# A change to a kernel

A Trainium2 kernel in raw Bass. Each change is traced through the code before it is run; then its result is given, and at the end why.

## The inputs

From the reference program:

~~~python
D_MODEL = 1024
BATCH = 1
SEQ = 512
DEPTH = 2
GRID_W = 64
N_MIXERS = 2
NA_HEADS = 16
NA_HEAD_DIM = D_MODEL // NA_HEADS
NA_KH = 8
NA_KW = 16
DA_HEADS = 8
DA_HEAD_DIM = D_MODEL // (2 * DA_HEADS)
Q_BLOCK = 128
T5_BUCKETS = 32
T5_MAX_DIST = 128
D_FF = 2816
CONV_WIDTH = 3
PLE_DIM = 256
N_NORMS = 5
N_A_LAYERS = (DEPTH + 1) // 2
N_B_LAYERS = DEPTH // 2
EPS = 1e-6
DEPTH_2 = 1
CHUNK = 64
HEAD_DIM = 64
N_MIX_HEADS = D_MODEL // HEAD_DIM
MLA_HEADS = N_MIX_HEADS // 4
RWKV_HEADS = (N_MIX_HEADS - MLA_HEADS) // 2
GDN_HEADS = N_MIX_HEADS - MLA_HEADS - RWKV_HEADS
RWKV_WIDTH = RWKV_HEADS * HEAD_DIM
MLA_WIDTH = MLA_HEADS * HEAD_DIM
GDN_WIDTH = GDN_HEADS * HEAD_DIM
MIX_WIDTH = RWKV_WIDTH + MLA_WIDTH + GDN_WIDTH
RWKV_DECAY_LORA = 64
RWKV_ICLR_LORA = 64
RWKV_GATE_LORA = 128
RWKV_GN_EPS = 64e-5
MLA_NOPE_DIM = 64
MLA_ROPE_DIM = 32
MLA_QK_DIM = MLA_NOPE_DIM + MLA_ROPE_DIM
MLA_V_DIM = HEAD_DIM
MLA_Q_LORA = 256
MLA_KV_LORA = 128
ROPE_BASE = 10000.0
def setup_inputs(seed=0):
    out = dict(first_inputs(seed))
    for name, value in second_inputs(seed + 1).items():
        if name != "x":
            out[name + "_2"] = value
    return out
def setup_inputs(seed=0):
    import zlib
    import numpy as np
    out = dict(_drawn_inputs(seed))
    spreads = {}
    factors = {'t5_table': 3.665,
     'ffn_conv_b': 3.503,
     'rwkv_w2_2': 8.0,
     'rwkv_a0_2': 8.0,
     'rwkv_k_k_2': 2.976,
     'rwkv_k_a_2': 2.774,
     'rwkv_gn_g_2': 8.0,
     'rwkv_gn_b_2': 53.357,
     'mla_q_norm_g_2': 8.0,
     'mla_w_uq_2': 2.777,
     'mla_kv_norm_g_2': 8.0,
     'mla_q_qk_g_2': 8.0,
     'mla_k_qk_g_2': 8.0,
     'gdn_o_norm_g_2': 7.171,
     'ln_ffn_g_2': 4.636,
     'rwkv_r_k_2': 2.807}
    for name, (base, spread) in spreads.items():
        noise = np.random.default_rng([zlib.crc32(name.encode()), seed]).standard_normal(out[name].shape)
        drawn = base * np.exp(spread * noise) if base else spread * noise
        out[name] = jnp.asarray(drawn.astype(out[name].dtype))
    for name, factor in factors.items():
        out[name] = (out[name] * factor).astype(out[name].dtype)
    return out
~~~

## The kernel

This version passes the check below. Parts that the changes do not touch are left out, as marked.

~~~python
import math
from collections import namedtuple
from contextlib import ExitStack
import numpy as np
import concourse.bass as bass
from concourse import mybir
F32 = mybir.dt.float32
F32R = mybir.dt.float32r
I32 = mybir.dt.int32
ALU = mybir.AluOpType
ACT = mybir.ActivationFunctionType
AX = mybir.AxisListType
LN_EXP = "natural_log_exp_and_others"
P = 128
S = 512
TT = S // P
D = 1024
DT = D // P
GRID_W, GRID_H = 64, 8
NA_HEADS, NA_KH, NA_KW = 16, 8, 16
QC = 16
NB = GRID_W // QC
# ... lines 23 to 29 left out
FT = FF // P
PLE_T = 2
FF2_T = 32
# ... lines 33 to 40 left out
BLK = 8
RING = 4
SLOTS = 4
FIRST = 3
# ... lines 45 to 48 left out
PARAMS = {}
# ... lines 50 to 57 left out
        PARAMS[name] = at
# ... lines 59 to 129 left out
class Program:
    def __init__(self, nc, ctx, dram):
        self.nc, self.dram = nc, dram
        self.sb = lambda name, shape, dt=F32: ctx.enter_context(nc.sbuf_tensor(name, shape, dt))
        with ExitStack() as under:
            self.qk_hi = under.enter_context(nc.sbuf_tensor("qk_hi", [P, 4, S], F32R))
        self.X = self.sb("X", [P, DT, S])
        self.H = self.sb("H", [P, DT, S])
        self.rstd = self.sb("rstd", [P, S])
        self.ring = self.sb("ring", [P, RING, BLK * P])
        self.par = self.sb("par", [P, N_PARAMS])
        self.const = self.sb("const", [P, N_CONSTS])
        self.ring_full = [ctx.enter_context(nc.semaphore(f"ring_full{i}")) for i in range(RING)]
        self.chunk_split = ctx.enter_context(nc.semaphore("chunk_split"))
# ... lines 144 to 146 left out
        self.chunk_done = ctx.enter_context(nc.semaphore("chunk_done"))
        self.g = 0
    def c(self, name, rows=slice(0, P)):
        at, n = CONSTS[name]
        return self.const[rows, at:at + n]
    def p(self, name, j=0, rows=slice(0, P)):
        return self.par[rows, PARAMS[name] + j:PARAMS[name] + j + 1]
    def refill(self, sp, n, after=0):
        w = self.dram["weights"]
        g0 = self.g + after
# ... lines 157 to 167 left out
class Stage:
    def __init__(self, prog, name):
        self.k, self.name, self.sems = prog, name, {}
    def __enter__(self):
        self.ctx = ExitStack()
# ... lines 173 to 181 left out
    def sem(self, name):
        self.sems[name] = self.k.nc.alloc_semaphore(f"{self.name}_{name}")
        return self.sems[name]
    def sb(self, name, shape, dt=F32):
        return self.ctx.enter_context(self.k.nc.sbuf_tensor(f"{self.name}_{name}", shape, dt))
# ... lines 187 to 195 stand in the diff
            self.w_hi = st.sb("w_hi", [P, slots, BLK * P], F32R)
            self.w_lo = st.sb("w_lo", [P, slots, BLK * P], F32R)
            self.r_hi = st.sb("r_hi", [P, rhs_slots or rhs_tiles, S], F32R)
# ... lines 199 to 205 stand in the diff
        return self.r_lo[:, n, :] if n < self.rhs_slots else self.more[n - self.rhs_slots][1]
    def round_chunk(self, act, turn, c):
        k, g = self.k, self.g0 + c
        act.wait_ge(k.ring_full[g % RING], turn * 16 + 16 * (g // RING + 1))
        if c >= self.slots:
            act.wait_ge(k.chunk_done, turn * RING + (g - self.slots + 1))
        act.activation(self.w_hi[:, c % self.slots, :], k.ring[:, g % RING, :], ACT.Copy).then_inc(self.w_rounded, 1)
    def split_chunk(self, dve, turn, c):
        k, g = self.k, self.g0 + c
        dve.wait_ge(self.w_rounded, turn * RING + (c + 1 - self.done_ahead))
        dve.tensor_tensor(self.w_lo[:, c % self.slots, :], k.ring[:, g % RING, :], self.w_hi[:, c % self.slots, :].bitcast(F32),
                          ALU.subtract).then_inc(k.chunk_split, 1)
    def round_rhs(self, act, src, slot):
        act.activation(self.hi(slot), src, ACT.Copy).then_inc(self.rhs_rounded, 1)
    def split_rhs(self, dve, src, slot, ready):
        dve.wait_ge(self.rhs_rounded, ready)
        dve.tensor_tensor(self.lo(slot), src, self.hi(slot).bitcast(F32),
                          ALU.subtract).then_inc(self.rhs_split, 1)
    def multiply(self, pe, psum, c, block, rhs_slot, start, stop):
        cols = slice(block * P, block * P + P)
        hi, lo = self.w_hi[:, c % self.slots, cols], self.w_lo[:, c % self.slots, cols]
        pe.matmul(psum, hi, self.hi(rhs_slot), start=start, stop=False)
        pe.matmul(psum, hi, self.lo(rhs_slot), start=False, stop=False)
        return pe.matmul(psum, lo, self.hi(rhs_slot), start=False, stop=stop)
def linker(eng, sem):
    count = [0]
    def link(ins):
        ins.then_inc(sem, 1)
        count[0] += 1
        eng.wait_ge(sem, count[0])
    return link
def load_weights(k, sp, g):
    sp.dma_start(k.ring[:, g, :], k.dram["weights"][g, :, :]).then_inc(k.ring_full[g], 16)
def load_start(k, sp):
    load_weights(k, sp, 0)
    for j in range(DT):
# ... lines 242 to 306 stand in the diff
        with eng.Fori(0, full // step) as turn:
# ... lines 308 to 333 stand in the diff
        if c >= ahead:
            split(0, c + SLOTS)
    with eng.Fori(0, n // RING - 2) as turn:
        for c in range(RING, 2 * RING):
            step(turn, c)
# ... lines 339 to 344 left out
def down_steps(eng, n, rhs, split, more=0, between=None):
    loops = n // RING - 2
# ... lines 347 to 355 left out
    for c in range((loops + 1) * RING, n):
        if c + 2 < n:
            rhs(0, c + 2)
        if c + SLOTS < n + more:
            split(0, c + SLOTS)
# ... lines 361 to 532 stand in the diff
    def evacuation(st, bank, tile_done, bank_free):
        gate, conv, gelu, value = (k.H[:, 2 * n:2 * n + 2, :] for n in range(4))
        step, gelu_done, mid_done = (st.sem(f"ffn{layer}_{n}") for n in ("step", "gelu_done", "mid_done"))
        def begin(dve):
            dve.sem_inc(mid_done, 2)
            dve.sem_inc(step, 1)
        def vector(dve, turn, j):
# ... lines 540 to 543 left out
            if j % 2:
                dve.tensor_tensor(value[:, b, :], bank(j), k.rstd[:, :], ALU.mult).then_inc(bank_free, 1)
# ... lines 546 to 567 left out
        def mid_ready(act, turn, c):
            act.wait_ge(mid_done, turn * 4 + (c + 3))
# ... lines 570 to 577 left out
def neighborhood(k, st, sp_, banks, sb, rhs, out):
    KEYS = GRID_H * KC
    PAIRS = NA_HEADS // 2
# ... lines 581 to 584 left out
    bias = sb("bias", [P, 4, NB, KEYS])
# ... lines 586 to 589 left out
    acc = banks[:, 0:3, :]
# ... lines 591 to 599 left out
    g0 = k.g
# ... lines 601 to 680 left out
        for _ in range(5):
# ... lines 682 to 707 left out
        last = PAIRS - 1
# ... lines 709 to 714 left out
        chunk((2, last), middle=lambda: scores(last, 1))
# ... lines 716 to 733 left out
        def split(c):
            sp_.split_chunk(dve, 0, c)
# ... lines 736 to 815 left out
        last = PAIRS - 1
# ... lines 817 to 882 left out
        last = PAIRS - 1
# ... lines 884 to 911 left out
    sq, ms = k.H[:, 4:6, :], k.H[:, 6:8, :]
# ... lines 913 to 916 left out
    acc = banks[:, 0:3, :]
# ... lines 918 to 921 left out
     halved, mixed, turned, t_free, weighed, o_out, squared, summed, ms_out, rs_done, normed, out_rounded, out_split, x_kept, qk_rounded, qk_split) = (st.sem(f"da_{n}") for n in (
         "x_squared", "gathered", "x_summed", "lned", "rstd_done", "evacuated", "lam_loaded", "prep", "lam_exped", "scored", "added",
         "maxed", "exped", "inverted", "halved", "mixed", "turned", "t_free", "weighed", "o_out", "squared", "summed", "ms_out",
         "rs_done", "normed", "out_rounded", "out_split", "x_kept", "qk_rounded", "qk_split"))
    rel_loaded = [st.sem(f"da_rel_loaded{n}") for n in range(2)]
    g0 = k.g + at
    def bank(c):
        return o_ps if c == FIRST else acc[:, c % 3, :]
# ... lines 930 to 933 left out
        first = blocks_before(n - 1) // DT if n else 0
# ... lines 935 to 1065 left out
        def split(c):
            sp_.split_chunk(dve, 0, at + c)
# ... lines 1068 to 1232 left out
    def round_x(act, j):
        act.activation(sp_.hi(rhs[j]), k.X[:, j, :], ACT.Copy, scale=k.p("g10", j)).then_inc(sp_.rhs_rounded, 1)
    def square_x(act, j):
        act.activation(k.H[:, j, :], k.X[:, j, :], ACT.Square).then_inc(x_squared, 1)
    def lo_x(dve, j):
        dve.wait_ge(sp_.rhs_rounded, rhs_at + j + 1)
        dve.scalar_tensor_tensor(out=sp_.lo(rhs[j]), in0=k.X[:, j, :], scalar=k.p("g10", j), in1=sp_.hi(rhs[j]).bitcast(F32),
                                 op0=ALU.mult, op1=ALU.subtract).then_inc(sp_.rhs_split, 1)
    def gather_x(dve, j):
        dve.wait_ge(x_squared, 2 * j + 2)
        dve.tensor_tensor(k.H[:, 2 * j, :], k.H[:, 2 * j, :], k.H[:, 2 * j + 1, :], ALU.add).then_inc(gathered, 1)
# ... lines 1244 to 1246 left out
AHEAD = 2
IN_SLOTS = 3
# ... lines 1249 to 1257 left out
    mid = sb("mid", [P, FT, S])
    proj_a = sb("proj_a", [P, 4, S])
    proj_b = mid[:, 4:8, :]
    pre, gate, prod = mid[:, 8:10, :], mid[:, 10:12, :], mid[:, 12:14, :]
# ... lines 1262 to 1265 left out
    g0 = k.g
    down_bank = [4, 5, 6, 7, 0, 1, 2, 3]
# ... lines 1268 to 1274 left out
    def out(o):
        return banks[:, down_bank[o], :]
    def chunk_done(eng, c):
        eng.wait_ge(k.chunk_done, g0 + c + 1)
    def up_done(eng, turn, j):
        eng.wait_ge(k.chunk_done, turn * 4 + (g0 + UP + j + 1))
    def out_done(eng, o):
        if o < DT - 1:
            eng.wait_ge(s["tile_done"], o + 1)
        else:
            chunk_done(eng, PB - 1)
# ... lines 1286 to 1292 left out
    ev = ffn_in_out(k, layer, mid)(st, up_bank, up_done, s["bank_free"])
    def sync(sp, pt_free=None, buffers_free=None):
        if pt_free:
            pt_free(sp)
        sp.dma_start(pt[:, :, :], k.dram["pT"][layer].rearrange("(t p) s -> p t s", p=P)).then_inc(s["pt_loaded"], 16)
        att.sync(sp, buffers_free) if buffers_free else att.sync(sp)
        k.refill(sp, GATE + DT - WO + (AHEAD + 1 if layer else 0), WO)
# ... lines 1300 to 1331 left out
        def up(turn, j, free=True, between=None):
# ... lines 1333 to 1340 left out
        def down(turn, c, start=False, stop=False):
# ... lines 1342 to 1348 left out
                    mm.then_inc(s["tile_done"], 1)
# ... lines 1350 to 1367 left out
        up(0, 3, free=False, between=lambda: mean_square(7, 1))
        up(0, 4, free=False)
        up(0, 5, free=False)
# ... lines 1371 to 1377 left out
        loops = (FT - 1) // RING - 1
# ... lines 1379 to 1523 left out
                    dve.tensor_tensor(k.X[:, j, :], k.X[:, j, :], m[:, j, :], ALU.add).then_inc(s["added"], 1)
# ... lines 1525 to 1529 left out
                dve.tensor_tensor(k.H[:, 0, :], k.H[:, 0, :], k.H[:, j, :], ALU.add).then_inc(s["gathered"], 1)
# ... lines 1531 to 1540 left out
        dve.sem_inc(s["bank_free"], 4)
# ... lines 1542 to 1596 left out
    def gpsimd(pool):
        ev.gpsimd(pool)
# ... lines 1599 to 1606 left out
        sp_ = Splitter(k, st, DT, DT + 2)
# ... lines 1608 to 1632 left out
            def _(sp):
                tail0.sync(sp)
                tail1.sync(sp, tail0.pt_free, tail0.buffers_free)
            @block.tensor
            def _(pe):
                tail0.tensor(pe)
                tail1.tensor(pe)
            @block.vector
            def _(dve):
                tail0.vector(dve)
                tail1.vector(dve)
            @block.scalar
            def _(act):
                tail0.scalar(act)
                tail1.scalar(act)
            @block.gpsimd
            def _(pool):
                tail0.gpsimd(pool)
                tail1.gpsimd(pool)
# ... lines 1652 to 1657 left out
class Ahead:
    def __init__(self, k, st, sp_, banks):
        self.k, self.sp_, self.banks = k, sp_, banks
        self.squared, self.gathered, self.summed, self.lned, self.rstd_done = (
            st.sem(f"ahead_{n}") for n in ("squared", "gathered", "summed", "lned", "rstd_done"))
        self.ctx = ExitStack()
    def place(self):
        k = self.k
        with ExitStack() as ctx:
            def sb(name, shape, dt=F32R):
                return ctx.enter_context(k.nc.sbuf_tensor(f"ahead_{name}", shape, dt))
            sb("under", [P, HYBRID_WORDS - LAYER_WORDS], F32)
            self.r_hi = sb("r_hi", [P, DT, S])
            self.w_hi, self.w_lo = (sb(name, [P, IN_SLOTS, BLK * P]) for name in ("w_hi", "w_lo"))
            self.r_lo = sb("r_lo", [P, DT, S])
# ... lines 1673 to 1675 left out
    def round_x(self, act, j):
        act.activation(self.r_hi[:, j, :], self.k.X[:, j, :], ACT.Copy, scale=self.k.p("ln_mix", j)).then_inc(self.sp_.rhs_rounded, 1)
    def square_x(self, act, j):
        act.activation(self.k.H[:, j, :], self.k.X[:, j, :], ACT.Square).then_inc(self.squared, 1)
    def lo_x(self, dve, j):
        dve.wait_ge(self.sp_.rhs_rounded, 2 * LAYER_RHS + j + 1)
        dve.scalar_tensor_tensor(out=self.r_lo[:, j, :], in0=self.k.X[:, j, :], scalar=self.k.p("ln_mix", j),
                                 in1=self.r_hi[:, j, :].bitcast(F32), op0=ALU.mult, op1=ALU.subtract).then_inc(self.sp_.rhs_split, 1)
    def gather_x(self, dve, j):
        dve.wait_ge(self.squared, j + 1)
        if j > 1:
            dve.wait_ge(self.gathered, j - 1)
        dve.tensor_tensor(self.k.H[:, 0, :], self.k.H[:, 0, :], self.k.H[:, j, :], ALU.add).then_inc(self.gathered, 1)
    def tensor(self, pe, pre_done):
        k, sp_ = self.k, self.sp_
# ... lines 1691 to 1702 left out
    def scalar(self, act, gate_added):
# ... lines 1704 to 1708 left out
        act.wait_ge(self.summed, 1)
        act.activation(k.rstd[:, :], self.banks[:, 6, :], ACT.Ln, scale=1.0 / D, bias=k.eps[:, 0:1]).then_inc(self.lned, 1)
        act.wait_ge(self.lned, 1)
        act.activation(k.rstd[:, :], k.rstd[:, :], ACT.Exp, scale=-0.5).then_inc(self.rstd_done, 1)
    def vector(self, dve):
        k, c = self.k, 2 * LAYER_CHUNKS + AHEAD
        dve.wait_ge(self.sp_.w_rounded, c + 1)
        dve.tensor_tensor(self.w_lo[:, AHEAD % IN_SLOTS, :], k.ring[:, c % RING, :], self.w_hi[:, AHEAD % IN_SLOTS, :].bitcast(F32),
                          ALU.subtract).then_inc(k.chunk_split, 1)
# ... lines 1718 to 1720 left out
def mixer_inputs(k, ahead, pi, kr, bi, ki, pc, rows2, cols):
    order = in2_order()
# ... lines 1723 to 1729 stand in the diff
        omm = st.sb("omm", [P, 11])
        omka = st.sb("omka", [P, MIX_T])
# ... lines 1732 to 1744 left out
        g0 = k.g
# ... lines 1746 to 1751 left out
        with k.nc.Block() as block:
            @block.sync
            def _(sp):
                k.refill(sp, IN_T - AHEAD - 1, AHEAD + 1)
            @block.tensor
            def _(pe):
# ... lines 1758 to 1927 left out
                        dve.sem_inc(s["bank_free"], 1)
                    else:
                        dve.tensor_tensor(pi[:, order[c], :], acc[:, c % 4, :], k.rstd[:, :], ALU.mult).then_inc(s["bank_free"], 1)
# ... lines 1931 to 2019 left out
def chunk_operators(k, pi, bi, kr, ki, mt, n0, pc, el, rows, cols):
# ... lines 2021 to 2023 left out
    PAIRS = 2 * MIX_T
# ... lines 2025 to 2038 left out
        ps = st.ps("ps", [P, 8, S])
# ... lines 2040 to 2050 left out
        def bank(i, n):
            if i == 0 and n < 6:
                n = (n + 4) % 6
            return SETUP[((0, 9, 20, 31, 42, 51)[i] + n) % 3]
# ... lines 2055 to 2609 left out
        self.ms = ms
# ... lines 2611 to 2616 left out
    def c(self, name, rows=slice(0, P)):
        at, n = MLA_CONSTS[name]
        return self.mc[rows, at:at + n]
def recurrence(k, mt, n0, qt, y0, pi, la):
# ... lines 2621 to 2623 left out
    with Stage(k, "rec") as st:
# ... lines 2625 to 2627 left out
        ready, stepped, y_done, added = (st.sem(n) for n in ("ready", "stepped", "y_done", "added"))
        loaded, weights_loaded, squared, scaled, silued, gq_done, trig, chain, sin_done, summed = (st.sem(n) for n in (
            "loaded", "weights_loaded", "squared", "scaled", "silued", "gq_done", "trig", "chain", "sin_done", "summed"))
        with k.nc.Block() as block:
# ... lines 2632 to 2693 left out
            def _(dve):
# ... lines 2695 to 2717 left out
                dve.tensor_scalar(la.gq, k.par[:, at:at + 2], MLA_QK ** -0.5, None, ALU.mult).then_inc(gq_done, 1)
# ... lines 2719 to 2725 left out
                dve.wait_ge(added, 2 * NCH)
# ... lines 2727 to 2729 left out
C3 = TWO_PI - C1 - C2
ROUND = 1.5 * 2 ** 23
# ... lines 2732 to 2738 stand in the diff
        ms = la.ms
        vt = st.sb("vt", [P, TT, 256])
        t2 = st.sb("t2", [P, 2, S])
        nmax, tot, inv = (st.sb(n, [P, 2, 2]) for n in ("nmax", "tot", "inv"))
        names = ("mean_done", "squared", "var_done", "ln_done", "rs_done", "o_mid", "o_done", "out_done", "a_ps", "a_out", "qk_sq", "v_ps", "v_out",
                 "cos_done", "sin_times", "roped", "normed", "scored", "masked", "maxed", "exped", "inverted", "w_done", "turned", "et_out",
                 "weighed", "tile_a", "tile_b", "added", "lat_ln", "lat_rs")
        s = {n: st.sem(n) for n in names}
# ... lines 2747 to 2755 left out
        misc = pi[r32, MISC, :]
        s_ps, t_ps, o_ps = a[:, 0:2, :], a[:, 2:4, :], ms[:, 1:3, :]
# ... lines 2758 to 2763 stand in the diff
            return a[:, 1 + w % 3, :]
# ... lines 2765 to 2771 stand in the diff
                    pe.wait_ge(s["squared"], w + 1)
                    if w >= 3:
                        pe.wait_ge(s["ln_done"], w - 2)
                    pe.matmul(sc(w), k.c("heads"), sq[order[w]], start=True, stop=True).then_inc(s["var_done"], 1)
                def up(u):
# ... lines 2777 to 2839 left out
                        mm.then_inc(s["tile_b"], 1)
# ... lines 2841 to 2918 left out
                out_b(5, 3)
                for m in range(7):
# ... lines 2921 to 2926 stand in the diff
                    act.wait_ge(s["var_done"], w + 1)
                    if w < 6:
                        n = order[w]
                        eps = 1 if n < MIX_T else 0
                        act.activation(sq[n], sc(w), ACT.Ln, scale=1.0 / 64, bias=k.eps[:, eps:eps + 1]).then_inc(s["ln_done"], 1)
# ... lines 2932 to 2937 left out
                    act.activation(nrs[at], sc(w), ACT.Ln, scale=1.0 / MLA_QK, bias=k.eps[:, 0:1]).then_inc(s["ln_done"], 1)
# ... lines 2939 to 2942 left out
                def head_square(n):
                    src = (q + key[0:2] + [misc])[n]
                    dst = nsq[n] if n < 5 else nsq[5][r32, :]
# ... lines 2946 to 3028 left out
                for n in range(2 * TT):
# ... lines 3030 to 3032 left out
                    if n in (1, 2, 3):
                        sp_.round_chunk(act, 0, n + 2)
                    elif n in (5, 6):
# ... lines 3036 to 3043 stand in the diff
                def evacuate(u):
                    dve.wait_ge(s["a_ps"], u + 1)
                    dst = (q + key)[u - 3]
                    dve.tensor_tensor(dst, va(u), la.rs_q if u < 6 else la.rs_kv, ALU.mult).then_inc(s["a_out"], 1)
# ... lines 3048 to 3059 left out
                    dve.tensor_tensor(sq[n], y[n], gate, ALU.mult).then_inc(s["out_done"], 1)
# ... lines 3061 to 3092 left out
                    dve.tensor_tensor(k.X[:, m, :], k.X[:, m, :], acc[m % 2], ALU.add).then_inc(s["added"], 1)
# ... lines 3094 to 3136 left out
                for n in range(2 * TT):
# ... lines 3138 to 3143 left out
                    if n in (1, 2, 3):
                        sp_.split_chunk(dve, 0, n + 2)
                    elif n in (5, 6):
                        sp_.split_chunk(dve, 0, n + 1)
# ... lines 3148 to 3182 stand in the diff
        pi = sb("pi", [P, IN_T, S])
        bi = sb("bi", [P, MIX_T, S])
        kr = sb("kr", [P, MIX_T, TT, 2, P])
# ... lines 3186 to 3188 left out
        with ExitStack() as ctx2:
            def sb2(name, shape):
                return ctx2.enter_context(k.nc.sbuf_tensor(name, shape, F32))
# ... lines 3192 to 3194 left out
            mixer_inputs(k, ahead, pi, kr, bi, ki, pc, rows2, cols)
            ahead.ctx.close()
            mt, n0 = sb2("mt", [P, 2 * MIX_T, NCH, CHUNK]), sb2("n0", [P, 2 * MIX_T, NCH, CHUNK])
            rows = [pi[:, R_WA, :], pi[:, R_G, :], rows2]
# ... lines 3199 to 3208 stand in the diff
        k.eps = k.sb("eps", [P, 4])
        with Stage(k, "eps") as st:
            with nc.Block() as block:
                @block.vector
                def _(dve):
                    for j, v in enumerate((EPS, GN_EPS, -math.pi / 2, 0.0)):
                        dve.memset(k.eps[:, j:j + 1], v)
        with ExitStack() as both:
            banks = both.enter_context(nc.psum_tensor("l_banks", [P, 8, S], F32))
            ahead = layers(k, banks)
# ... lines 3219 to 3279 left out
    first = np.clip(query - NA_KW // 2, 0, GRID_W - NA_KW)
# ... lines 3281 to 3307 left out
    dram = {n: nc.dram_tensor(n, a.shape, mybir.dt.from_np(a.dtype), kind="ExternalInput").ap()
            for n, a in arrays.items()}
    dram["outT"] = nc.dram_tensor("outT", (D, S), F32, kind="ExternalOutput").ap()
# ... lines 3311 to 3313 left out
~~~

## The check

Each version is built for the chip and then run in the instruction-level simulator with its race detector on. The run must end, and the outputs must be finite and agree with the reference within bounds. A version can fail by a data race, a semaphore race, a deadlock, NaN or inf, wrong values, a read of memory that it has not written, or a refusal by the build. The simulator fills memory that was never written with NaN and refuses most reads of bytes that still belong to an earlier tile.

## Change 1, to the kernel above

~~~diff
--- before.py
+++ after.py
@@ -187,9 +187,9 @@
     def ps(self, name, shape):
         return self.ctx.enter_context(self.k.nc.psum_tensor(f"{self.name}_{name}", shape, F32))
 class Splitter:
-    def __init__(self, k, st, rhs_tiles, rhs_slots=None, slots=SLOTS, ahead=None):
+    def __init__(self, k, st, rhs_tiles, rhs_slots=None, slots=SLOTS, ahead=None, done_ahead=0, prefix=""):
         self.k, self.g0, self.rhs_slots, self.slots = k, k.g, rhs_slots or rhs_tiles, slots
-        self.done_ahead = AHEAD + 1 if ahead else 0
+        self.done_ahead = done_ahead
         if ahead:
             self.w_hi, self.w_lo, self.r_hi, self.r_lo = ahead.w_hi, ahead.w_lo, ahead.r_hi, ahead.r_lo
         else:
@@ -199,7 +199,7 @@
             self.r_lo = st.sb("r_lo", [P, rhs_slots or rhs_tiles, S], F32R)
         self.more = []
         self.w_rounded, self.rhs_rounded, self.rhs_split = (
-            st.sem(n) for n in ("w_rounded", "rhs_rounded", "rhs_split"))
+            st.sem(prefix + n) for n in ("w_rounded", "rhs_rounded", "rhs_split"))
     def hi(self, n):
         return self.r_hi[:, n, :] if n < self.rhs_slots else self.more[n - self.rhs_slots][0]
     def lo(self, n):
@@ -242,65 +242,6 @@
         sp.dma_start(k.X[:, j, :], k.dram["xT"][j * P:j * P + P, :]).then_inc(k.x_loaded[j], 16)
     for g in range(1, RING):
         load_weights(k, sp, g)
-def keep_busy(pe, k, bank, n):
-    for _ in range(n):
-        pe.matmul(bank, k.c("ones"), k.const[:, 0:S], start=True, stop=True)
-class Front:
-    def __init__(self, k, st, splitter, rhs=None, pre=None, ms=None):
-        self.k, self.s, self.rhs, self.pre = k, splitter, rhs, pre
-        if pre:
-            self.ms = ms if ms is not None else st.ps("ms", [P, 2, S])
-            self.squared, self.gathered, self.summed, self.lned, self.rstd_done = (
-                st.sem(n) for n in ("squared", "gathered", "summed", "lned", "rstd_done"))
-    def scalar(self, act):
-        k, s = self.k, self.s
-        s.round_chunk(act, 0, 0)
-        for j in range(DT):
-            if self.pre:
-                act.activation(s.r_hi[:, j, :], k.X[:, j, :], ACT.Copy, scale=k.p(self.pre, j)).then_inc(s.rhs_rounded, 1)
-            else:
-                s.round_rhs(act, self.rhs[:, j, :], j)
-        for c in range(1, s.slots):
-            s.round_chunk(act, 0, c)
-        if self.pre:
-            for j in range(DT):
-                act.activation(k.H[:, j, :], k.X[:, j, :], ACT.Square).then_inc(self.squared, 1)
-    def scalar_rstd(self, act):
-        k = self.k
-        if self.pre:
-            act.preload_act_table_set(LN_EXP)
-            act.wait_ge(self.summed, 1)
-            act.activation(k.rstd[:, :], self.ms[:, 1, :], ACT.Ln, scale=1.0 / D, bias=k.eps[:, 0:1]).then_inc(self.lned, 1)
-            act.wait_ge(self.lned, 1)
-            act.activation(k.rstd[:, :], k.rstd[:, :], ACT.Exp, scale=-0.5).then_inc(self.rstd_done, 1)
-    def vector(self, dve):
-        k, s = self.k, self.s
-        s.split_chunk(dve, 0, 0)
-        for j in range(DT):
-            if self.pre:
-                dve.wait_ge(s.rhs_rounded, j + 1)
-                dve.scalar_tensor_tensor(out=s.r_lo[:, j, :], in0=k.X[:, j, :], scalar=k.p(self.pre, j),
-                                         in1=s.r_hi[:, j, :].bitcast(F32), op0=ALU.mult,
-                                         op1=ALU.subtract).then_inc(s.rhs_split, 1)
-            else:
-                s.split_rhs(dve, self.rhs[:, j, :], j, j + 1)
-        s.split_chunk(dve, 0, 1)
-        s.split_chunk(dve, 0, 2)
-        if self.pre:
-            for j in range(1, DT):
-                dve.wait_ge(self.squared, j + 1)
-                if j > 1:
-                    dve.wait_ge(self.gathered, j - 1)
-                dve.tensor_tensor(k.H[:, 0, :], k.H[:, 0, :], k.H[:, j, :], ALU.add).then_inc(self.gathered, 1)
-        if s.slots > 3:
-            s.split_chunk(dve, 0, 3)
-    def vector_rstd(self, dve):
-        if self.pre:
-            dve.wait_ge(self.rstd_done, 1)
-    def tensor_after(self, pe):
-        if self.pre:
-            pe.wait_ge(self.gathered, DT - 1)
-            pe.matmul(self.ms[:, 1, :], self.k.c("ones"), self.k.H[:, 0, :], start=True, stop=True).then_inc(self.summed, 1)
 def turns(eng, n, step=4):
     full = n // step * step
     if full:
@@ -308,26 +249,6 @@
             yield turn * step, step
     if n > full:
         yield full, n - full
-def slots_ahead(eng, n, split, step=None, first=None):
-    loops = max((n - SLOTS) // RING - 1, 0)
-    if first:
-        first(eng)
-    for c in range(min(RING, n)):
-        if step:
-            step(0, c)
-        if c + SLOTS < n:
-            split(0, c + SLOTS)
-    if loops:
-        with eng.Fori(0, loops) as turn:
-            for c in range(RING, 2 * RING):
-                if step:
-                    step(turn, c)
-                split(turn, c + SLOTS)
-    for c in range((loops + 1) * RING, n):
-        if step:
-            step(0, c)
-        if c + SLOTS < n:
-            split(0, c + SLOTS)
 def up_steps(eng, n, split, step, rhs, ahead=0):
     for c in range(RING):
         step(0, c)
@@ -361,172 +282,6 @@
 class Evacuation:
     def __init__(self, vector=None, scalar=None, gpsimd=None, begin=None, mid_ready=None):
         self.vector, self.scalar, self.gpsimd, self.begin, self.mid_ready = vector, scalar, gpsimd, begin, mid_ready
-def project(k, name, n_tiles, rhs, evacuation, pre=None):
-    with Stage(k, name) as st:
-        sp_ = Splitter(k, st, DT)
-        front = Front(k, st, sp_, rhs, pre)
-        acc = st.ps("acc", [P, 4, S])
-        bank_free = st.sem("bank_free")
-        g0 = k.g
-        def tile_done(eng, turn, j):
-            eng.wait_ge(k.chunk_done, turn * 4 + (g0 + j + 1))
-        ev = evacuation(st, lambda j: acc[:, j % 4, :], tile_done, bank_free)
-        with k.nc.Block() as block:
-            @block.sync
-            def _(sp):
-                k.refill(sp, n_tiles)
-            @block.tensor
-            def _(pe):
-                def tile(turn, j, first=False, between=None):
-                    pe.wait_ge(bank_free, turn * 4 + (j + 1))
-                    pe.wait_ge(k.chunk_split, turn * 4 + (g0 + j + 1))
-                    for b in range(DT):
-                        if first:
-                            pe.wait_ge(sp_.rhs_split, b + 1)
-                        mm = sp_.multiply(pe, acc[:, j % 4, :], j, b, b, b == 0, b == DT - 1)
-                        if between and b == DT // 2:
-                            between(pe)
-                    mm.then_inc(k.chunk_done, 1)
-                if g0:
-                    keep_busy(pe, k, acc[:, 3, :], 4)
-                for j in range(4):
-                    tile(0, j, first=j == 0)
-                    if j == 1:
-                        front.tensor_after(pe)
-                with pe.Fori(0, n_tiles // 4 - 1) as turn:
-                    for j in range(4):
-                        tile(turn, j + 4)
-                for j in range(n_tiles // 4 * 4, n_tiles):
-                    tile(0, j)
-            @block.vector
-            def _(dve):
-                if ev.begin:
-                    ev.begin(dve)
-                dve.sem_inc(bank_free, 4)
-                front.vector(dve)
-                slots_ahead(dve, n_tiles, lambda turn, c: sp_.split_chunk(dve, turn, c),
-                          ev.vector and (lambda turn, j: ev.vector(dve, turn, j)), front.vector_rstd)
-            @block.scalar
-            def _(act):
-                if not pre:
-                    act.preload_act_table_set(LN_EXP)
-                front.scalar(act)
-                slots_ahead(act, n_tiles, lambda turn, c: sp_.round_chunk(act, turn, c),
-                          ev.scalar and (lambda turn, j: ev.scalar(act, turn, j)), front.scalar_rstd)
-            if ev.gpsimd:
-                @block.gpsimd
-                def _(pool):
-                    ev.gpsimd(pool)
-        k.g += n_tiles
-def up_down(k, name, n_up, n_down, evacuation, mid, pre):
-    with Stage(k, name) as st:
-        sp_ = Splitter(k, st, DT, DT + 2)
-        banks = st.ps("banks", [P, 8, S])
-        front = Front(k, st, sp_, None, pre, banks[:, 6:8, :])
-        bank_free, tile_done, added, stored = (st.sem(n) for n in ("bank_free", "tile_done", "added", "stored"))
-        g0, g1 = k.g, k.g + n_up
-        down_bank = [4, 5, 6, 7, 0, 1, 2, 3]
-        def bank(j):
-            return banks[:, j % 4, :]
-        def out(o):
-            return banks[:, down_bank[o], :]
-        def up_done(eng, turn, j):
-            eng.wait_ge(k.chunk_done, turn * 4 + (g0 + j + 1))
-        def out_done(eng, o):
-            if o < DT - 1:
-                eng.wait_ge(tile_done, o + 1)
-            else:
-                eng.wait_ge(k.chunk_done, g1 + n_down)
-        ev = evacuation(st, bank, up_done, bank_free)
-        with k.nc.Block() as block:
-            @block.sync
-            def _(sp):
-                k.refill(sp, n_up + n_down)
-                for o in range(DT):
-                    sp.wait_ge(added, o + 1)
-                    sp.dma_start(k.dram["outT"][o * P:o * P + P, :], k.X[:, o, :]).then_inc(stored, 16)
-                sp.wait_ge(stored, 16 * DT)
-            @block.tensor
-            def _(pe):
-                def up(turn, j, first=False):
-                    pe.wait_ge(bank_free, turn * 4 + (j + 1))
-                    pe.wait_ge(k.chunk_split, turn * 4 + (g0 + j + 1))
-                    for b in range(DT):
-                        if first:
-                            pe.wait_ge(sp_.rhs_split, b + 1)
-                        mm = sp_.multiply(pe, bank(j), j, b, b, b == 0, b == DT - 1)
-                    mm.then_inc(k.chunk_done, 1)
-                def down(turn, c, start=False, stop=False):
-                    pe.wait_ge(sp_.rhs_split, turn * RING + (DT + c + 1))
-                    pe.wait_ge(k.chunk_split, turn * RING + (g1 + c + 1))
-                    for o in range(DT):
-                        if start and o >= 4:
-                            pe.wait_ge(bank_free, n_up + o - 3)
-                        mm = sp_.multiply(pe, out(o), n_up + c, o, DT + c % 2, start, stop)
-                        if stop and o < DT - 1:
-                            mm.then_inc(tile_done, 1)
-                    mm.then_inc(k.chunk_done, 1)
-                keep_busy(pe, k, banks[:, 3, :], 4)
-                for j in range(8):
-                    up(0, j, first=j == 0)
-                    if j == 1:
-                        front.tensor_after(pe)
-                with pe.Fori(0, n_up // 4 - 2) as turn:
-                    for j in range(8, 12):
-                        up(turn, j)
-                for c in range(RING):
-                    down(0, c, start=c == 0)
-                loops = (n_down - 1) // RING - 1
-                with pe.Fori(0, loops) as turn:
-                    for c in range(RING, 2 * RING):
-                        down(turn, c)
-                for c in range((loops + 1) * RING, n_down):
-                    down(0, c, stop=c == n_down - 1)
-            @block.vector
-            def _(dve):
-                if ev.begin:
-                    ev.begin(dve)
-                dve.sem_inc(bank_free, 4)
-                front.vector(dve)
-                front.vector_rstd(dve)
-                def rhs(turn, c):
-                    sp_.split_rhs(dve, mid[:, turn * RING + c, :], DT + c % 2, turn * RING + (DT + c + 1))
-                up_steps(dve, n_up, lambda turn, c: sp_.split_chunk(dve, turn, c), lambda turn, j: ev.vector(dve, turn, j),
-                         rhs)
-                down_steps(dve, n_down, rhs, lambda turn, c: sp_.split_chunk(dve, turn, n_up + c))
-                for o in range(DT):
-                    out_done(dve, o)
-                    dve.tensor_tensor(k.X[:, o, :], k.X[:, o, :], out(o), ALU.add).then_inc(added, 1)
-            @block.scalar
-            def _(act):
-                front.scalar(act)
-                front.scalar_rstd(act)
-                def rhs(turn, c):
-                    if c >= 2:
-                        act.wait_ge(k.chunk_done, turn * RING + (g1 + c - 1))
-                    ev.mid_ready(act, turn, c)
-                    sp_.round_rhs(act, mid[:, turn * RING + c, :], DT + c % 2)
-                up_steps(act, n_up, lambda turn, c: sp_.round_chunk(act, turn, c), lambda turn, j: ev.scalar(act, turn, j),
-                         rhs)
-                down_steps(act, n_down, rhs, lambda turn, c: sp_.round_chunk(act, turn, n_up + c))
-        k.g += n_up + n_down
-def scaled_out(k, dst, scales=None):
-    def evacuation(st, bank, tile_done, bank_free):
-        def vector(dve, turn, j):
-            tile_done(dve, turn, j)
-            scale = 1.0 if scales is None else k.par[:, bass.ds(turn * 4 + (j + PARAMS[scales]), 1)]
-            dve.scalar_tensor_tensor(out=dst[:, turn * 4 + j, :], in0=bank(j), scalar=scale,
-                                     in1=k.rstd[:, :], op0=ALU.mult, op1=ALU.mult).then_inc(bank_free, 1)
-        return Evacuation(vector)
-    return evacuation
-def added_out(k):
-    def evacuation(st, bank, tile_done, bank_free):
-        def vector(dve, turn, j):
-            tile_done(dve, turn, j)
-            dve.tensor_tensor(k.X[:, turn * 4 + j, :], k.X[:, turn * 4 + j, :], bank(j),
-                              ALU.add).then_inc(bank_free, 1)
-        return Evacuation(vector)
-    return evacuation
 def ffn_in_out(k, layer, mid):
     cw = [PARAMS[f"cw{layer}{j}"] for j in range(3)]
     cb = PARAMS[f"cb{layer}"]
@@ -1723,7 +1478,7 @@
     shifted = [c for c in range(IN_T) if order[c] not in (MISC, G_GATE, G_GATE + 1, G_GATE + 2, M_Q, M_Q + 1, M_KV)]
     with Stage(k, "in2") as st:
         st.sb("ahead", [P, AHEAD_WORDS])
-        sp_ = Splitter(k, st, DT, slots=IN_SLOTS, ahead=ahead)
+        sp_ = Splitter(k, st, DT, slots=IN_SLOTS, ahead=ahead, done_ahead=AHEAD + 1)
         acc, side = ahead.banks[:, 0:4, :], ahead.banks[:, 4:8, :]
         bank_a, bank_b, bank_c, bank_d = (side[:, n, :] for n in range(4))
         raw1 = st.sb("raw1", [P, S])
@@ -2732,7 +2487,143 @@
 PI_BELOW = float(np.nextafter(np.float32(math.pi), np.float32(0)))
 OUT_SLOTS = 3
 OUT_A = [5, 6, 7, 0, 1, 2]
-def mixer_tail(k, pi, y, la):
+def relu_squared(k, mid):
+    def evacuation(st, bank, tile_done, bank_free):
+        relu = k.H[:, 0:4, :]
+        relu_free = st.sem("relu_free")
+        def begin(dve):
+            dve.sem_inc(relu_free, 4)
+        def vector(dve, turn, j):
+            tile_done(dve, turn, j)
+            dve.wait_ge(relu_free, turn * 4 + (j + 1))
+            dve.scalar_tensor_tensor(out=relu[:, j % 4, :], in0=bank(j), scalar=0.0, in1=k.rstd[:, :],
+                                     op0=ALU.max, op1=ALU.mult).then_inc(bank_free, 1)
+        def scalar(act, turn, j):
+            act.wait_ge(bank_free, turn * 4 + (j + 5))
+            act.activation(mid[:, turn * 4 + j, :], relu[:, j % 4, :], ACT.Square).then_inc(relu_free, 1)
+        def mid_ready(act, turn, c):
+            act.wait_ge(relu_free, turn * 4 + (c + 5))
+        return Evacuation(vector, scalar, begin=begin, mid_ready=mid_ready)
+    return evacuation
+class Network:
+    def __init__(self, k):
+        self.k = k
+        with ExitStack() as ctx:
+            def sb(name, shape, dt=F32R):
+                return ctx.enter_context(k.nc.sbuf_tensor(f"net_{name}", shape, dt))
+            self.r_hi = sb("r_hi", [P, DT + 2, S])
+            self.w_hi = sb("w_hi", [P, SLOTS, BLK * P])
+            self.r_lo = sb("r_lo", [P, DT + 2, S])
+            sb("pad_r", [P, 2 * S])
+            self.w_lo = sb("w_lo", [P, SLOTS, BLK * P])
+            sb("pad_w", [P, S])
+            self.mid = sb("mid", [P, FF2_T, S], F32)
+    def begin(self, st, added, free):
+        k = self.k
+        self.added, self.free = added, free
+        self.g0, self.g1 = k.g, k.g + FF2_T
+        self.sp_ = Splitter(k, st, DT, DT + 2, ahead=self, prefix="net_")
+        names = ("squared", "gathered", "summed", "lned", "rstd_done", "bank_free", "tile_done", "out_added", "stored")
+        self.s = {n: st.sem(f"net_{n}") for n in names}
+        self.ev = relu_squared(k, self.mid)(st, self.bank, self.up_done, self.s["bank_free"])
+    def bank(self, j):
+        return self.free[j % 4]
+    def out(self, o):
+        return self.free[(4 + o) % DT]
+    def up_done(self, eng, turn, j):
+        eng.wait_ge(self.k.chunk_done, turn * 4 + (self.g0 + j + 1))
+    def round_x(self, act, j):
+        act.wait_ge(self.added, DT + j + 1)
+        act.activation(self.r_hi[:, j, :], self.k.X[:, j, :], ACT.Copy, scale=self.k.p("ln_ffn", j)).then_inc(self.sp_.rhs_rounded, 1)
+    def square_x(self, act, j):
+        act.activation(self.k.H[:, j, :], self.k.X[:, j, :], ACT.Square).then_inc(self.s["squared"], 1)
+    def lo_x(self, dve, j):
+        dve.wait_ge(self.sp_.rhs_rounded, j + 1)
+        dve.scalar_tensor_tensor(out=self.r_lo[:, j, :], in0=self.k.X[:, j, :], scalar=self.k.p("ln_ffn", j),
+                                 in1=self.r_hi[:, j, :].bitcast(F32), op0=ALU.mult, op1=ALU.subtract).then_inc(self.sp_.rhs_split, 1)
+    def gather_x(self, dve, j):
+        dve.wait_ge(self.s["squared"], j + 1)
+        if j > 1:
+            dve.wait_ge(self.s["gathered"], j - 1)
+        dve.tensor_tensor(self.k.H[:, 0, :], self.k.H[:, 0, :], self.k.H[:, j, :], ALU.add).then_inc(self.s["gathered"], 1)
+    def sync(self, sp):
+        for o in range(DT):
+            sp.wait_ge(self.s["out_added"], o + 1)
+            sp.dma_start(self.k.dram["outT"][o * P:o * P + P, :], self.k.X[:, o, :]).then_inc(self.s["stored"], 16)
+        sp.wait_ge(self.s["stored"], 16 * DT)
+    def tensor(self, pe):
+        k, sp_ = self.k, self.sp_
+        def up(turn, j):
+            if j >= 4:
+                pe.wait_ge(self.s["bank_free"], turn * 4 + (j + 1))
+            pe.wait_ge(k.chunk_split, turn * 4 + (self.g0 + j + 1))
+            for b in range(DT):
+                mm = sp_.multiply(pe, self.bank(j), j, b, b, b == 0, b == DT - 1)
+            mm.then_inc(k.chunk_done, 1)
+        def down(turn, c, start=False, stop=False):
+            pe.wait_ge(sp_.rhs_split, turn * RING + (DT + c + 1))
+            pe.wait_ge(k.chunk_split, turn * RING + (self.g1 + c + 1))
+            for o in range(DT):
+                if start and o >= 4:
+                    pe.wait_ge(self.s["bank_free"], FF2_T + o - 3)
+                mm = sp_.multiply(pe, self.out(o), FF2_T + c, o, DT + c % 2, start, stop)
+                if stop and o < DT - 1:
+                    mm.then_inc(self.s["tile_done"], 1)
+            mm.then_inc(k.chunk_done, 1)
+        for b in range(DT):
+            pe.wait_ge(sp_.rhs_split, b + 1)
+            for j in range(FIRST):
+                if b == 0:
+                    pe.wait_ge(k.chunk_split, self.g0 + j + 1)
+                    pe.wait_ge(self.added, DT + j + 1)
+                mm = sp_.multiply(pe, self.bank(j), j, b, b, b == 0, b == DT - 1)
+                if b == DT - 1:
+                    mm.then_inc(k.chunk_done, 1)
+        pe.wait_ge(self.s["gathered"], DT - 1)
+        pe.matmul(self.free[7], k.c("ones"), k.H[:, 0, :], start=True, stop=True).then_inc(self.s["summed"], 1)
+        for j in range(FIRST, 8):
+            up(0, j)
+        with pe.Fori(0, FF2_T // 4 - 2) as turn:
+            for j in range(8, 12):
+                up(turn, j)
+        for c in range(RING):
+            down(0, c, start=c == 0)
+        loops = (FF2_T - 1) // RING - 1
+        with pe.Fori(0, loops) as turn:
+            for c in range(RING, 2 * RING):
+                down(turn, c)
+        for c in range((loops + 1) * RING, FF2_T):
+            down(0, c, stop=c == FF2_T - 1)
+    def vector(self, dve):
+        k, sp_ = self.k, self.sp_
+        self.ev.begin(dve)
+        dve.sem_inc(self.s["bank_free"], 4)
+        dve.wait_ge(self.s["rstd_done"], 1)
+        def rhs(turn, c):
+            sp_.split_rhs(dve, self.mid[:, turn * RING + c, :], DT + c % 2, turn * RING + (DT + c + 1))
+        up_steps(dve, FF2_T, lambda turn, c: sp_.split_chunk(dve, turn, c), lambda turn, j: self.ev.vector(dve, turn, j), rhs)
+        down_steps(dve, FF2_T, rhs, lambda turn, c: sp_.split_chunk(dve, turn, FF2_T + c))
+        for o in range(DT):
+            if o < DT - 1:
+                dve.wait_ge(self.s["tile_done"], o + 1)
+            else:
+                dve.wait_ge(k.chunk_done, self.g1 + FF2_T)
+            dve.tensor_tensor(k.X[:, o, :], k.X[:, o, :], self.out(o), ALU.add).then_inc(self.s["out_added"], 1)
+    def scalar(self, act):
+        k, sp_ = self.k, self.sp_
+        act.preload_act_table_set(LN_EXP)
+        act.wait_ge(self.s["summed"], 1)
+        act.activation(k.rstd[:, :], self.free[7], ACT.Ln, scale=1.0 / D, bias=k.eps[:, 0:1]).then_inc(self.s["lned"], 1)
+        act.wait_ge(self.s["lned"], 1)
+        act.activation(k.rstd[:, :], k.rstd[:, :], ACT.Exp, scale=-0.5).then_inc(self.s["rstd_done"], 1)
+        def rhs(turn, c):
+            if c >= 2:
+                act.wait_ge(k.chunk_done, turn * RING + (self.g1 + c - 1))
+            self.ev.mid_ready(act, turn, c)
+            sp_.round_rhs(act, self.mid[:, turn * RING + c, :], DT + c % 2)
+        up_steps(act, FF2_T, lambda turn, c: sp_.round_chunk(act, turn, c), lambda turn, j: self.ev.scalar(act, turn, j), rhs)
+        down_steps(act, FF2_T, rhs, lambda turn, c: sp_.round_chunk(act, turn, FF2_T + c))
+def mixer_end(k, pi, y, la, net):
     with Stage(k, "mt") as st:
         sp_ = Splitter(k, st, DT, slots=OUT_SLOTS)
         a = st.ps("a", [P, 5, S])
@@ -2758,6 +2649,8 @@
         acc = [a[:, 4, :], ms[:, 0, :]]
         last = [a[:, 4, :], ms[:, 0, :], a[:, 0, :], a[:, 1, :], a[:, 2, :], a[:, 3, :], ms[:, 1, :], ms[:, 2, :]]
         g0 = k.g
+        k.g += DT
+        net.begin(st, s["added"], last)
         def va(u):
             return (a[:, 4, :], a[:, 0, :], ms[:, 0, :])[u % 3]
         def sc(w):
@@ -2765,7 +2658,8 @@
         with k.nc.Block() as block:
             @block.sync
             def _(sp):
-                k.refill(sp, DT)
+                k.refill(sp, DT + 2 * FF2_T, -DT)
+                net.sync(sp)
             @block.tensor
             def _(pe):
                 def var(w):
@@ -2921,6 +2815,7 @@
                     out_b(m, 4)
                 out_b(7, 3)
                 out_b(7, 4)
+                net.tensor(pe)
             @block.scalar
             def _(act):
                 def ln(w):
@@ -3036,8 +2931,16 @@
                         sp_.round_chunk(act, 0, n + 1)
                     if n == TT + 1:
                         heads_out(0)
+                net.sp_.round_chunk(act, 0, 0)
                 empty(2 * TT - 1)
+                net.sp_.round_chunk(act, 0, 1)
                 heads_out(1)
+                net.sp_.round_chunk(act, 0, 2)
+                for m in range(DT):
+                    net.round_x(act, m)
+                    net.square_x(act, m)
+                net.sp_.round_chunk(act, 0, 3)
+                net.scalar(act)
             @block.vector
             def _(dve):
                 link = linker(dve, s["inverted"])
@@ -3148,35 +3051,28 @@
                     if n == TT + 1:
                         dve.wait_ge(sp_.rhs_rounded, 7)
                         dve.tensor_tensor(sp_.r_lo[:, 3, :], o_ps[:, 0, :], sp_.r_hi[:, 3, :].bitcast(F32), ALU.subtract).then_inc(sp_.rhs_split, 1)
+                net.sp_.split_chunk(dve, 0, 0)
+                net.sp_.split_chunk(dve, 0, 1)
                 dve.wait_ge(sp_.rhs_rounded, 8)
                 dve.tensor_tensor(sp_.r_lo[:, 4, :], o_ps[:, 1, :], sp_.r_hi[:, 4, :].bitcast(F32), ALU.subtract).then_inc(sp_.rhs_split, 1)
-                for m in range(DT):
-                    if m == DT - 1:
-                        dve.wait_ge(k.chunk_done, g0 + DT)
-                    else:
-                        dve.wait_ge(s["tile_b"], m + 1)
-                    dve.tensor_tensor(k.X[:, m, :], k.X[:, m, :], last[m], ALU.add).then_inc(s["added"], 1)
-                dve.wait_ge(s["added"], 2 * DT)
-        k.g += DT
-def relu_squared(k, mid):
-    def evacuation(st, bank, tile_done, bank_free):
-        relu = k.H[:, 0:4, :]
-        relu_free = st.sem("relu_free")
-        def begin(dve):
-            dve.sem_inc(relu_free, 4)
-        def vector(dve, turn, j):
-            tile_done(dve, turn, j)
-            dve.wait_ge(relu_free, turn * 4 + (j + 1))
-            dve.scalar_tensor_tensor(out=relu[:, j % 4, :], in0=bank(j), scalar=0.0, in1=k.rstd[:, :],
-                                     op0=ALU.max, op1=ALU.mult).then_inc(bank_free, 1)
-        def scalar(act, turn, j):
-            act.wait_ge(bank_free, turn * 4 + (j + 5))
-            act.activation(mid[:, turn * 4 + j, :], relu[:, j % 4, :], ACT.Square).then_inc(relu_free, 1)
-        def mid_ready(act, turn, c):
-            act.wait_ge(relu_free, turn * 4 + (c + 5))
-        return Evacuation(vector, scalar, begin=begin, mid_ready=mid_ready)
-    return evacuation
+                net.sp_.split_chunk(dve, 0, 2)
+                for m in range(DT + 1):
+                    if m < DT:
+                        if m == DT - 1:
+                            dve.wait_ge(k.chunk_done, g0 + DT)
+                        else:
+                            dve.wait_ge(s["tile_b"], m + 1)
+                        dve.tensor_tensor(k.X[:, m, :], k.X[:, m, :], last[m], ALU.add).then_inc(s["added"], 1)
+                    if m:
+                        net.lo_x(dve, m - 1)
+                    if m > 2:
+                        net.gather_x(dve, m - 2)
+                net.gather_x(dve, DT - 1)
+                net.sp_.split_chunk(dve, 0, 3)
+                net.vector(dve)
+        k.g += 2 * FF2_T
 def hybrid(k, ahead):
+    net = Network(k)
     with ExitStack() as ctx:
         def sb(name, shape):
             return ctx.enter_context(k.nc.sbuf_tensor(name, shape, F32))
@@ -3199,10 +3095,7 @@
             chunk_operators(k, pi, bi, kr, ki, mt, n0, pc, el, rows, cols)
             la = Latent(pi, bi, ki, kr, ctx.enter_context(k.nc.psum_tensor("la_ms", [P, 3, S], F32)))
             recurrence(k, mt, n0, [bi[:, i, :] for i in range(MIX_T)] + [gk[:, i, :] for i in range(MIX_T)], (v, gv), pi, la)
-        mixer_tail(k, pi, y, la)
-    with ExitStack() as ctx:
-        mid = ctx.enter_context(k.nc.sbuf_tensor("mid", [P, FF2_T, S], F32))
-        up_down(k, "ff", FF2_T, FF2_T, relu_squared(k, mid), mid, "ln_ffn")
+        mixer_end(k, pi, y, la, net)
 def build(nc, dram):
     with ExitStack() as ctx:
         k = Program(nc, ctx, dram)
~~~

### Trace

1. Hunks in order. Splitter: `done_ahead` becomes a parameter, and `prefix` goes into three semaphore names. Removed: `keep_busy`, `Front`, `slots_ahead`, `project`, `up_down`, `scaled_out`, `added_out`. in2 passes `done_ahead=AHEAD + 1`. `relu_squared` moves up and `Network` is new: SBUF r_hi, w_hi, r_lo, w_lo, mid, twelve semaphores plus `relu_free`, PSUM through `free`. `mixer_tail` becomes `mixer_end`: `k.g += DT` moves before the block, refill takes `DT + 2 * FF2_T, -DT`, net calls are added on five queues, and the final `added` wait goes. `hybrid` makes `Network(k)` first.

2. Splitter. Before, `ahead` gave done_ahead 3; in2 now passes AHEAD + 1 = 3. For net, `ahead=self` supplies the buffers with done_ahead 0, so `split_chunk(dve, 0, c)` waits for net_w_rounded of c+1, and ACT rounds chunks 0, 1, 2, 3 in order. Names such as mt_net_w_rounded do not clash with mt_w_rounded. Equivalent for in2, consistent for net.

3. Chunk numbering. The mixer Splitter is built before `k.g += DT`, and `g0 = k.g` is also taken before it. `net.begin` then sees G+8, so net.g0 = G+8 and g1 = G+40. `refill(..., -DT)` starts at `self.g + after` = G and asks for 72 chunks, which is 8+64. The body of refill is left out, but its start and count equal the two former calls together. `k.g += 2 * FF2_T` closes at G+72.

4. Can the ring deadlock? Net chunks 0 to 3 take the ring slots of mixer chunks 4 to 7. ACT rounds mixer chunks 3, 4, 5 at n=1..3 and 6, 7 at n=5, 6; DVE splits the same ones in its loop. All eight have been split before net chunk 0 is asked for, if refill frees a slot at the split. Suppose it frees only at chunk_done: net chunks 0 and 1 would need mixer chunks 4 and 5. Net chunk 2 would need chunk 6, whose last use may be `out_b(7, 3)`. That lies behind heads_out(1), which ACT issues before round 2, and behind the lo of slot 4, which DVE issues before split 2. The eight `last` banks are distinct, so PE waits for no add of the second pass in the printed lines. No cycle in either reading.

5. Queue order around heads_out. DVE waits in split 1 for ACT's round 1, which follows `empty(2 * TT - 1)`. That needs the final transposes, and they rest on DVE work inside the finished loop. DVE then waits for rhs_rounded 8, which heads_out(1) supplies without needing split 2. Progress holds.

6. The residual tail. DVE m=0 adds X0 (added 9); m=1 adds X1, then lo_x(0) waits net rhs_rounded 1, and ACT's round_x(0) waited added DT+1 = 9. m=3 adds X3, does lo_x(2), then gather_x(1), waiting squared 2. m=8 does lo_x(7) and gather_x(6); gather_x(7) follows, making gathered 7. ACT alternates round and square, so each is met. gather_x(j) waits gathered j-1, which covers the same-engine read after write that the Trainium skill's Vector page says DRAIN does not make safe. X[m] is written on DVE and read again by lo_x there: rhs_rounded m+1 rests on ACT's wait for the add's completion, so that is ordered too.

7. PSUM. `last` gives free = a4, ms0, a0, a1, a2, a3, ms1, ms2: eight separate banks. PE's first pass writes free[0..2]; at b=0 it waits added 9, 10, 11, so each bank's DVE add has completed. At b=7 it waits rhs_split 8, which rests on round_x(7) and so added 16. Up tile 3 (free[3]) comes later, and `summed` into free[7] waits gathered 7; both are covered. The Trainium skill's PSUM page makes two engines on one bank and quadrant an error, so these waits matter.

8. Three groups open at once: banks a4, ms0 and a0 each get one start at b=0 and stop at b=7. The zero region is a bank, so none clears another. chunk_done rises by 3 at b=7, in j order, above the mixer's eight.

9. Up tiles: j=4 waits bank_free 5, being 4 from `sem_inc` plus the evacuation of tile 0 from free[0]. The loop runs 32//4-2 = 6 trips; turn 0 j=8 waits 9, turn 5 j=11 waits 32. Tile 3 needs no bank_free wait, per step 7. DVE's first evacuations write H[0..3]; they follow rstd_done, hence summed, hence all gathers and the PE read of H[0].

10. Down: c=0 writes out(0..3) = free[4..7]. ACT's Ln of free[7] preceded rstd_done, and rhs_split 9 comes far later on DVE. out(4) = free[0] waits bank_free 33 = 4+29, the evacuation of tile 28, which used free[0]; out(7) waits 36, tile 31 in free[3]. Loops = 31//4-1 = 6, then c=28..31, the last with stop. ACT's slot reuse at c=2 waits chunk_done g1+1; r_hi has slots 8 and 9. DVE's last adds wait tile_done 1..7, then g1+32. The output DMA waits out_added and then stored 128.

11. SBUF overlay. Sizes in KiB: r_hi 20, w_hi 16, r_lo 20, pad 4, w_lo 16, pad 2, mid 64, sum 142; the old up_down had 72+64 = 136. The 6 KiB growth is small and the total cannot be formed. Net names lie over pi, bi, kr and further tensors, as `Ahead.place` does.

12. Does an overlay write meet a live reader? round_x and lo_x begin after added 9, so PE has completed everything up to out_b(0, 4); what remains reads the mt stage's splitter. Its buffers are not hit by r_hi or r_lo (offsets 0 to 20 and 36 to 56 KiB), which lie low, where pi begins.

13. The early ones are w_hi slots 0 to 2 and w_lo slots 0 to 2. w_hi starts 20 KiB in, inside pi if IN_T is near the number of projected tiles; w_lo starts 60 KiB in, near kr. Readers still pending then include the last transposes and the weighing matmuls. Where the exponentials and their transposed copies lie is left out. The scores of n=7 were consumed before ACT finished the loop, so q and key operands are no longer being read. The two pads place w_lo and mid at chosen offsets; the printed lines show no conflict.

14. Operand legality: SBUF to F32R Copy with a per-partition scale, a subtract against a bitcast, Ln from PSUM. All have the engines and memories of the removed Front. Each slot of w_hi, w_lo, r_hi and r_lo is written before PE's chunk_split or rhs_split wait passes. No printed line still calls a removed helper; left-out lines cannot be checked.

15. Weighing: every printed semaphore count closes, as do banks and ring order. The riskiest new access is the early write of net.w_hi and net.w_lo over hybrid buffers during the attention tail; `empty(2 * TT - 1)` follows only the first round, so its safety rests on placement. For the residual path, `act.wait_ge(self.added, DT + j + 1)` closes. The forecast is a pass, with a data race on the overlay as the main alternative.

Verdict before the run: it passes the check (chance of passing: 69 in 100).

### Result

The version passed the check. It also gave the right result on a Trainium2 chip.

## Why change 1 passed

A near version failed with a data race:

~~~text
PsumBankConflict: PSUM bank conflict (core 0): PE WRITE(mt_a) and the earlier DVE READ(mt_a) both use PSUM bank 3, partitions 0-31, and nothing orders them: the earlier instruction is DVE instruction #1587 and engine PE is only synchronized with DVE instructions through #1586.
Prior Instruction I-16111 : DVE TensorTensor wait:S[mt_tile_b]>=3 out=[dt.float32@X_set+1024:[[4096, 128], [1, 512]]] in=[dt.float32@X_set+1024:[[4096, 128], [1, 512]], dt.float32@mt_a_set:[[2560, 128], [1, 512]]] op=AluOpType.add  update:S[mt_added]++1
[cut]
~~~

From that version to this one:

~~~diff
--- before.py
+++ after.py
@@ -2556,5 +2556,5 @@
         def up(turn, j):
             if j >= 4:
-                pe.wait_ge(self.s["bank_free"], turn * 4 + (j - 3))
+                pe.wait_ge(self.s["bank_free"], turn * 4 + (j + 1))
             pe.wait_ge(k.chunk_split, turn * 4 + (self.g0 + j + 1))
             for b in range(DT):
@@ -2566,5 +2566,5 @@
             for o in range(DT):
                 if start and o >= 4:
-                    pe.wait_ge(self.s["bank_free"], FF2_T + o - 7)
+                    pe.wait_ge(self.s["bank_free"], FF2_T + o - 3)
                 mm = sp_.multiply(pe, self.out(o), FF2_T + c, o, DT + c % 2, start, stop)
                 if stop and o < DT - 1:
@@ -2576,4 +2576,5 @@
                 if b == 0:
                     pe.wait_ge(k.chunk_split, self.g0 + j + 1)
+                    pe.wait_ge(self.added, DT + j + 1)
                 mm = sp_.multiply(pe, self.bank(j), j, b, b, b == 0, b == DT - 1)
                 if b == DT - 1:
@@ -2597,4 +2598,5 @@
         k, sp_ = self.k, self.sp_
         self.ev.begin(dve)
+        dve.sem_inc(self.s["bank_free"], 4)
         dve.wait_ge(self.s["rstd_done"], 1)
         def rhs(turn, c):
~~~

The easiest place to break was the first three up tiles. `Network.tensor` multiplies into `self.free[0..2]`, the PSUM banks of `last[0]`, `last[1]` and `last[2]`, which DVE is still adding into `k.X`. PE's first wait, `rhs_split` 1, comes from `lo_x(0)`. DVE issues that after the adds of m=0 and m=1 but before the add of m=2, so `rhs_split` 1 says nothing about the third bank.

The line that keeps it right is `pe.wait_ge(self.added, DT + j + 1)` at b == 0. For j=2 it waits for 11, the eight adds of the first pass plus three of the second.

The near version lacks this line. Its other differing lines move PE's `bank_free` counts by four and leave out DVE's increment of 4; PE's first three tiles wait on no `bank_free`, so those lines do not bear on this pair. The message names the pair: a PE write to mt_a, against DVE I-16111, which waits `mt_tile_b` >= 3 and reads mt_a at offset 0 and X at +1024. That is the m=2 add from `a[:, 0, :]`, which is `last[2]`. PE was ordered only through DVE #1586, likely `lo_x(0)`, one before #1587.

The rule is in the message, and the PSUM page agrees: two engines on one bank and quadrant at once raise PSUM_COLLISION. The passing version also gave the right result on a Trainium2 chip; the near version on a chip is not run.

The trace in hindsight. Step 7 decided it: PE waits for 9, 10 and 11 on `added` before writing `free[0..2]`, which is the line that the near version lacks. Two steps are false. Step 1 says net calls are added "on five queues"; the diff adds them on four, sync, tensor, scalar and vector. Step 4 says that PE waits for no add of the second pass in the printed lines; `Network.tensor` waits for three of them, `added` 9, 10 and 11, as step 7 says. These waits come after the mixer's last `out_b`, so they close no cycle.

Step 15 ranked the SBUF overlay as the riskiest access, while the fault that the near version shows lay in PSUM. Steps 4, 5, 12 and 13 rested on left-out lines or on guessed placement. The run shows no deadlock or overlay race in this build, and the chip run gave the right result; the individual buffer positions stay unprinted.

To carry over. When one stage's matmuls are started over the previous stage's final evacuation, check for each PSUM bank that PE's waits cover that bank's own last reader, for example by a semaphore raised by that reader or by a later compute instruction of the same engine; an operand's wait may be met one DVE instruction too early.
